# A change to a kernel

A Trainium2 kernel in Tile for eight cores. Each change is traced through the code before it is run; then its result is given, and at the end why.

## The inputs

From the reference program:

~~~python
D_MODEL = 1024
BATCH = 1
SEQ = 256
DEPTH = 2
GRID_W = 64
CTX_LEN = 256
F32 = jnp.float32
EPS = 1e-6
HY_WIDTH = 256
POOL_WINDOWS = (2, 4, 8, 16)
POOL_WIDTH = 256
POOL_GROUP = POOL_WIDTH // len(POOL_WINDOWS)
MLA_HEADS = 8
QK_NOPE = 64
QK_ROPE = 32
V_DIM = 64
Q_LORA = 384
KV_LORA = 256
MLA_WIDTH = MLA_HEADS * V_DIM
D_MIX = HY_WIDTH + POOL_WIDTH + MLA_WIDTH
IN_WIDTH = 3 * HY_WIDTH + POOL_WIDTH + Q_LORA + KV_LORA + QK_ROPE
IN_SPLITS = (3 * HY_WIDTH,
             3 * HY_WIDTH + POOL_WIDTH,
             3 * HY_WIDTH + POOL_WIDTH + Q_LORA,
             3 * HY_WIDTH + POOL_WIDTH + Q_LORA + KV_LORA)
SM_SCALE = (QK_NOPE + QK_ROPE) ** -0.5
ROPE_THETA = 10000.0
Q_BLOCK = 128
SHORT_CONV = 3
FILT_EMB = 33
FILT_BANDS = (FILT_EMB - 1) // 2
FILT_HIDDEN = 64
DECAY_TARGET = 1e-2
FAST_DECAY_PCT = 0.3
SLOW_DECAY_PCT = 1.5
D_FF = 2816
N_EXPERTS = 8
TOP_K = 2
EXPERT_FF = 2816
N_DENSE = (DEPTH + 1) // 2
N_MOE = DEPTH // 2
~~~

The reference program's inputs, by name, type and shape, before any split over the cores:

~~~text
x: bfloat16 [1, 256, 1024]
c: bfloat16 [1, 1024]
ctx: bfloat16 [1, 256, 1024]
c_ctx: bfloat16 [1024]
norm1_g: bfloat16 [2, 1024]
norm2_g: bfloat16 [2, 1024]
w_ada: bfloat16 [2, 1024, 6144]
b_ada: bfloat16 [2, 6144]
w_in: bfloat16 [2, 1024, 1696]
hy_short_w: bfloat16 [2, 3, 768]
hy_short_b: bfloat16 [2, 768]
filt_w1: bfloat16 [2, 33, 64]
filt_b1: bfloat16 [2, 64]
filt_freq1: bfloat16 [2, 64]
filt_w2: bfloat16 [2, 64, 64]
filt_b2: bfloat16 [2, 64]
filt_freq2: bfloat16 [2, 64]
filt_w3: bfloat16 [2, 64, 512]
hy_bias: bfloat16 [2, 256]
pool_w: bfloat16 [2, 4, 64, 64]
pool_scale: bfloat16 [2, 256]
q_norm_g: bfloat16 [2, 384]
w_uq: bfloat16 [2, 384, 768]
kv_norm_g: bfloat16 [2, 256]
w_ukv: bfloat16 [2, 256, 1024]
w_out: bfloat16 [2, 1024, 1024]
ffn_wg: bfloat16 [1, 1024, 2816]
ffn_wu: bfloat16 [1, 1024, 2816]
ffn_wd: bfloat16 [1, 2816, 1024]
moe_router: bfloat16 [1, 1024, 8]
moe_wg: bfloat16 [1, 8, 1024, 2816]
moe_wu: bfloat16 [1, 8, 1024, 2816]
moe_wd: bfloat16 [1, 8, 2816, 1024]
final_g: bfloat16 [1024]
~~~

## The kernel

This version passes the check below. Parts that the changes do not touch are left out, as marked.

~~~python
import math
import numpy as np
import ml_dtypes
import concourse.bass as bass
from concourse import mybir
from concourse.kernels.custom_comms import mesh
BF = mybir.dt.bfloat16
FH = mybir.dt.float16
F32 = mybir.dt.float32
AF = mybir.ActivationFunctionType
ALU = mybir.AluOpType
AX = mybir.AxisListType
GRP = [list(range(8))]
SH = ("core_a", "core_b", "hbm")
EPS = 1e-6
D = 1024
L = 256
FF = 2816
FS = 352
INW = 1696
SCALE = 96 ** -0.5
def input_shard_spec():
# ... lines 23 to 36 left out
def chan(core):
    return [128 * h + 16 * core + p for h in range(2) for p in range(16)]
def make_tables():
# ... lines 40 to 51 left out
    for w in (2, 4, 8, 16):
        m = np.zeros((L, L))
        for tt in range(L):
            lo, hi = max(tt - w // 2, 0), min(tt + w // 2, L)
            m[lo:hi, tt] = 1.0 / (hi - lo)
            m[tt, tt] -= 1.0
# ... lines 58 to 74 left out
    col = np.tile(np.arange(64), 4)
# ... lines 76 to 86 left out
    for r in range(8):
        for dup in range(2):
            kpt[r, 32 * dup:32 * dup + 32, 0, 0:32] = cos32[:, 32 * r:32 * r + 32]
            kpt[r, 32 * dup:32 * dup + 32, 0, 32:64] = 1.0
            kpt[r, 32 * dup:32 * dup + 32, 1, 0:32] = sin32[:, 32 * r:32 * r + 32]
    pos = np.arange(L, dtype=np.float32)
    tt = (pos / np.float32(L - 1))[:, None]
    w = (np.float32(2.0 * math.pi) * pos[:, None] / np.float32(L)).astype(np.float32)
    f = np.linspace(1e-4, 15, 16).astype(np.float32)[None]
    fw = (f * w).astype(np.float64)
# ... lines 97 to 99 left out
    iota = np.tile(np.arange(256.0)[None], (128, 1))
# ... lines 101 to 107 left out
def kernel(tc, ins, outs):
    nc = tc.nc
    V, S, T, G = nc.vector, nc.scalar, nc.tensor, nc.gpsimd
# ... lines 111 to 117 left out
    SYNC = mybir.DependencyInfo(mybir.DependencyClass.Sync, mybir.DependencyReason.DATA)
    NOSY = mybir.DependencyInfo(mybir.DependencyClass.NoSync, mybir.DependencyReason.SCHED_ONLY)
    chain = []
    gates = []
    def wdma(out, in_, depth=2):
        i = nc.sync.dma_start(out=out, in_=in_)
        if len(chain) >= depth:
            tc.add_manual_dep(i.ins, chain[-depth].ins.name, SYNC, reason="prefetch depth")
        while gates:
            tc.add_manual_dep(i.ins, gates.pop().ins.name, SYNC, reason="prefetch window")
        chain.append(i)
        return i
    def gate(inst):
        gates.append(inst)
    import contextlib
    st = contextlib.ExitStack()
    with st:
        mp = st.enter_context(tc.sbuf_pool(name="main", bufs=1))
        slab = st.enter_context(tc.sbuf_pool(name="slab", bufs=1))
        pp = st.enter_context(tc.psum_pool(name="ps", bufs=8))
        O_FFN, O_WIN, O_WO1, O_WO2, O_WG = 24576, 41984, 69120, 85504, 89600
        cnt = [0]
        def sl(shape, dt, off, nm):
            cnt[0] += 1
            return slab.tile(shape, dt, offset=off, name=f"{nm}_{cnt[0]}", tag=f"{nm}_{cnt[0]}")
        zones = {"st": [O_WG + 53248, O_WG + 65536], "mx": [0, 16384], "m2": [21504, 24576]}
        zpos = {}
        def zt(zone, shape, dt, nm):
            a, b = zones[zone]
            o = zpos.get(zone, a)
            n = int(np.prod(shape[1:])) * (4 if dt == F32 else 2)
            n = (n + 31) // 32 * 32
            assert o + n <= b, (zone, nm, o + n - b)
            zpos[zone] = o + n
            return sl(shape, dt, o, nm)
        def PS(dt=F32, n=512):
            return pp.tile([128, n], dt, name="psb", tag="psb")
        def mt(shape, dt, tag):
            return mp.tile(shape, dt, name=tag, tag=tag)
        def preload(name, after):
            i = S.preload_act_table_set(name)
            tc.add_manual_dep(i.ins, after.ins.name, NOSY, reason="table after last use")
            return i
        LE = "natural_log_exp_and_others"
        SI = "silu_and_others"
# ... lines 163 to 166 left out
        for l in range(2):
            ada.append(sl([128, 8, 768], BF, 0 if l == 0 else O_WG + 40960, "ada"))
        for h in range(4):
            wdma(ada[0][:, 2 * h:2 * h + 2, :], ins["w_ada"][0, 256 * h:256 * h + 256].rearrange("(k p) f -> p k f", p=128), 8)
# ... lines 171 to 184 left out
        win = {}
        def load_win(l, h0, h1, depth=2):
            if l not in win:
                win[l] = sl([128, 8, INW], BF, O_WIN, "win")
            for h in range(h0, h1):
                wdma(win[l][:, h, :], ins["w_in"][l, 128 * h:128 * h + 128], depth)
# ... lines 191 to 211 left out
        nc.scalar.dma_start(out=cp[:], in_=d_cp[bass.ds(pid_c, 1)].rearrange("a p f -> (a p) f"))
        load_win(0, 0, 8, 5)
        wdma(chh[:], d_ch[:])
        dcy = cp[:, 0:128].rearrange("p (a f c) -> p a f c", a=2, f=2)
# ... lines 216 to 232 left out
        def load_wo(l):
            w1 = sl([96, 8, 1024], BF, O_WO1, "wo1")
            w2 = sl([128, 2, 1024], BF, O_WO2, "wo2")
            wsrc = ins["w_out"][l]
            for h in range(2):
                wdma(w1[0:64, 4 * h:4 * h + 4], wsrc[512 + 256 * h:768 + 256 * h].rearrange("(r p) d -> p r d", p=64))
            for h in range(2):
                wdma(w1[64 + 16 * h:80 + 16 * h], wsrc[128 * h:128 * h + 128].rearrange("(r p) d -> p r d", p=16))
            for h in range(2):
                wdma(w2[64 * h:64 * h + 64], wsrc[256 + 128 * h:384 + 128 * h].rearrange("(b d) f -> d b f", b=2))
            wo[l] = (w1, w2)
        def load_ada1():
            for h in range(4):
                wdma(ada[1][:, 2 * h:2 * h + 2], ins["w_ada"][1, 256 * h:256 * h + 256].rearrange("(k p) f -> p k f", p=128))
        ffn = sl([128, 8704], BF, O_FFN, "ffn")
        fwg = ffn[:, 0:2816].rearrange("p (k f) -> p k f", k=8)
        fwu = ffn[:, 2816:5632].rearrange("p (k f) -> p k f", k=8)
        fwd = ffn[:, 5632:8704].rearrange("p (k f) -> p k f", k=3)
        def load_ffn():
            for w, nm in ((fwg, "ffn_wg"), (fwu, "ffn_wu")):
                for h in range(2):
                    wdma(w[:, 4 * h:4 * h + 4], ins[nm][0, 512 * h:512 * h + 512].rearrange("(k p) f -> p k f", p=128))
            wdma(fwd[:, 0:2, :], ins["ffn_wd"][0, 0:256].rearrange("(k p) f -> p k f", p=128))
            wdma(fwd[0:96, 2, :], ins["ffn_wd"][0, 256:352])
        wgc, wuc = [], []
        def load_gu(c):
            for z, (nm, lst) in enumerate((("moe_wg", wgc), ("moe_wu", wuc))):
                w = sl([128, 8, 256], BF, (O_WG if c < 8 else O_WIN - 65536) + 4096 * (2 * c + z), nm)
                wdma(w[:], ins[nm][0, 0].rearrange("(k p) f -> p k f", p=128)[:, :, 256 * c:256 * c + 256])
                lst.append(w)
        wd = []
        def load_wd(off, n0, n1):
            for a in range(n0, n1, 2):
                w = sl([128, 2, 1024], BF, off + 2048 * (a - n0), "wd")
                wdma(w[:], ins["moe_wd"][0, 0, 128 * a:128 * a + 256].rearrange("(k p) f -> p k f", p=128))
                for z in range(2):
                    wd.append(w[:, z])
        ps = PS(BF)
# ... lines 271 to 278 left out
        V.tensor_tensor(out=csb[:, 1], in0=csv, in1=csb[:, 0], op=ALU.subtract)
        badaT = vec1[:, 16:28].rearrange("p (l i) -> p l i", l=2)
        ps = PS(BF)
# ... lines 282 to 285 left out
        def ada_mod(l):
# ... lines 287 to 292 left out
            pv = ps[:, 0:24].rearrange("p (i h s) -> p i h s", i=6, h=2)
            V.tensor_tensor(out=t0[:], in0=pv[:, :, 0, :], in1=badaT[:, l].unsqueeze(2).to_broadcast([128, 6, 2]), op=ALU.add)
            V.tensor_tensor(out=m[:], in0=t0[:], in1=pv[:, :, 1, :], op=ALU.add)
            mall = mt([128, 8, 12], F32, f"modT{l}")
            modT.append(mall[:].rearrange("p r (i s) -> p (r i) s", i=6))
            return mall, m
        def exchange(items):
            with tc.collective(replica_groups=GRP, shared_outs=[o for o, *_ in items], sems=len(items)) as cc:
                incs = []
                for sem, (o, i, kind, pat) in zip(cc.sems, items):
                    incs.append(cc.remote_dma_broadcast_einops(o, i, remote_sem=sem, **{kind: pat}))
                for sem, inc, it in zip(cc.sems, incs, items):
                    cc.wait_inc(sem, inc, acquire=[it[0]])
        AG = "R p f -> S p R f"
# ... lines 307 to 335 left out
        ps = PS(BF, 1024)
# ... lines 337 to 345 left out
        def rstd(pssl, n, w):
            S.activation(lnT[:, 0:w], pssl, AF.Ln, bias=epst[:], scale=1.0 / n)
            S.activation(rsT[:, 0:w], lnT[:, 0:w], AF.Exp, scale=-0.5)
        def mkAB(l, g0, m0, tag, vec=None):
            A = mt([128, 8, 2], F32, tag)
            gv = (vec2 if vec is None else vec)[:, g0:g0 + 8].unsqueeze(2).to_broadcast([128, 8, 2])
            V.scalar_tensor_tensor(out=A[:], in0=modT[l][:, 8 * m0 + 8:8 * m0 + 16, :], scalar=1.0, in1=gv, op0=ALU.add, op1=ALU.mult)
            return A[:], modT[l][:, 8 * m0:8 * m0 + 8, :]
        def v4(ap, ns):
            return ap[:, :, 0:32 * ns].rearrange("p k (s i) -> p k s i", s=ns)
        def b4(ap, ns):
            return ap[:, :, 0:ns].unsqueeze(3).to_broadcast([128, 8, ns, 32])
        def sumsq(ns):
            w = 32 * ns
            S.activation(sqT[:, :, 0:w], xT[:, :, 0:w], AF.Square)
            ps = PS()
            for k in range(8):
                T.matmul(ps[:, 0:w], lhsT=oneb, rhs=sqT[:, k, 0:w], start=(k == 0), stop=(k == 7))
            rstd(ps[:, 0:w], 1024.0, w)
        def norm_mod(A, B, ns, outp):
            w = 32 * ns
            sumsq(ns)
            V.tensor_tensor(out=v4(t1T, ns), in0=v4(xT, ns), in1=b4(A, ns), op=ALU.mult)
            for h in range(2):
                ks = slice(4 * h, 4 * h + 4)
                V.tensor_tensor(out=t1T[:, ks, 0:w], in0=t1T[:, ks, 0:w], in1=rsT[:, 0:w].unsqueeze(1).to_broadcast([128, 4, w]), op=ALU.mult)
                last = V.tensor_tensor(out=v4(outp, ns)[:, ks], in0=v4(t1T, ns)[:, ks], in1=b4(B, ns)[:, ks], op=ALU.add)
            return last
        def resid(src, l, m, ns, mul=16.0, ks=slice(0, 8)):
            gt = modT[l][:, 8 * m:8 * m + 8, :]
            V.scalar_tensor_tensor(out=v4(t1T, ns)[:, ks], in0=src, scalar=mul, in1=b4(gt, ns)[:, ks], op0=ALU.mult, op1=ALU.mult)
            w = 32 * ns
            return V.tensor_tensor(out=xT[:, ks, 0:w], in0=xT[:, ks, 0:w], in1=t1T[:, ks, 0:w], op=ALU.add)
        w1f = zt("st", [33, 128], F32, "w1f")
        V.tensor_copy(w1f[:], w1b[:])
# ... lines 381 to 389 left out
        MAGIC = 12582912.0
        def sinlayer(psrc, i):
            V.tensor_scalar(out=fq[:, 2 * i:2 * i + 1], in0=vecB[:, 17 + 2 * i:18 + 2 * i], scalar1=I2P, scalar2=None, op0=ALU.mult)
            V.tensor_scalar(out=fa[:], in0=psrc, scalar1=vecB[:, 16 + 2 * i:17 + 2 * i], scalar2=fq[:, 2 * i:2 * i + 1], op0=ALU.add, op1=ALU.mult)
            V.tensor_scalar(out=fb[:], in0=fa[:], scalar1=MAGIC, scalar2=None, op0=ALU.add)
            V.tensor_scalar(out=fb[:], in0=fb[:], scalar1=MAGIC, scalar2=None, op0=ALU.subtract)
            V.tensor_tensor(out=fa[:], in0=fa[:], in1=fb[:], op=ALU.subtract)
            return S.activation(hdn[:], fa[:], AF.Sin, scale=2 * math.pi * (1 - 1e-7))
        ps = PS()
        T.matmul(ps[:, 0:256], lhsT=w1f[:], rhs=featT[0:33, :], start=True, stop=True)
        sinlayer(ps[:, 0:256], 0)
        ps = PS()
        T.matmul(ps[:, 0:256], lhsT=w2f[:], rhs=hdn[:], start=True, stop=True)
        lastsin = sinlayer(ps[:, 0:256], 1)
        preload(LE, lastsin)
        HRE = mt([128, 2, 2, 2, 32], F32, "HRE")
        HIM = mt([128, 2, 2, 2, 32], F32, "HIM")
        ps = PS(BF)
# ... lines 408 to 410 left out
        def filters():
            ps = PS()
            for th in range(2):
                T.matmul(ps[:, 128 * th:128 * th + 128], lhsT=hdn[:, 128 * th:128 * th + 128], rhs=w3f[:], start=True, stop=True)
            hf = zt("st", [128, 2, 2, 64], F32, "hf")
            for l in range(2):
# ... lines 417 to 420 left out
            for th in range(2):
                T.matmul(ps[:, 0:128], lhsT=oneb, rhs=hab[:, 128 * th:128 * th + 128], start=(th == 0), stop=(th == 1))
            T.matmul(ps[:, 128:192], lhsT=oneb[0:1, :], rhs=hbr[:], start=True, stop=True)
            nrm = mt([128, 2, 2, 32], F32, "nrm")
            hbb = mt([128, 2, 32], F32, "hbb")
            V.tensor_copy(nrm[:].rearrange("p a b c -> p (a b c)"), ps[:, 0:128])
            V.tensor_scalar(out=hbb[:].rearrange("p a b -> p (a b)"), in0=ps[:, 128:192], scalar1=1.0 / 256, scalar2=None, op0=ALU.mult)
            rn = mt([128, 2, 32], F32, "rn")
            V.tensor_tensor(out=rn[:], in0=nrm[:, :, 0, :], in1=nrm[:, :, 1, :], op=ALU.add)
            V.reciprocal(rn[:], rn[:])
            V.tensor_scalar(out=rn[:], in0=rn[:], scalar1=1.0 / 256, scalar2=None, op0=ALU.mult)
            hsd = zt("st", [128, 2, 2, 2, 32], FH, "hsd")
            V.tensor_tensor(out=hsd[:, 0], in0=hf[:, :, :, 0:32], in1=hf[:, :, :, 32:64], op=ALU.add)
            V.tensor_tensor(out=hsd[:, 1], in0=hf[:, :, :, 32:64], in1=hf[:, :, :, 0:32], op=ALU.subtract)
            ps = PS()
# ... lines 436 to 441 left out
            for l in range(2):
                rb = rn[:, l].unsqueeze(1).to_broadcast([128, 2, 32])
                bb = hbb[:, l].unsqueeze(1).to_broadcast([128, 2, 32])
                V.tensor_tensor(out=HRE[:, l, 0], in0=pv[:, 0, :, l, :], in1=rb, op=ALU.mult)
                V.tensor_tensor(out=HRE[:, l, 0], in0=HRE[:, l, 0], in1=bb, op=ALU.add)
                V.tensor_copy(HRE[:, l, 1], HRE[:, l, 0])
                V.tensor_tensor(out=HIM[:, l, 0], in0=pv[:, 1, :, l, :], in1=rb, op=ALU.mult)
# ... lines 449 to 454 left out
        def evac(o, i):
            evn[0] += 1
            if evn[0] % 2:
                S.copy(o, i)
            else:
                V.tensor_copy(o, i)
        def mixing(l, ns, cb1, cb2):
# ... lines 462 to 465 left out
            A, B = mkAB(l, gl, 0, f"A1_{l}", vecB)
            hT = mt([128, 8, 64], FH, "hT")
            W = win[l]
# ... lines 469 to 473 left out
            norm_mod(A, B, 2, hT)
            agr = sl([128, 8, 5, 64], FH, 16384, "agr")
            kT = zt("mx", [128, 8, 64], FH, "kT")
            u = mt([128, 8, w], FH, f"u{ns}")
            psm = PS()
            for j in range(5):
                for k in range(8):
                    T.matmul(psm[:, 64 * j:64 * j + 64], lhsT=W[:, k, 1024 + 128 * j:1152 + 128 * j], rhs=hT[:, k, :], start=(k == 0), stop=(k == 7))
            sq5 = mt([128, 5, 64], BF, "sq5")
            S.activation(sq5[:].rearrange("p a b -> p (a b)"), psm[:, 0:320], AF.Square)
            psk = PS()
            for j in range(2):
                for k in range(8):
                    T.matmul(psk[0:64, 64 * j:64 * j + 64], lhsT=wk2[:, k, 64 * j:64 * j + 64], rhs=hT[:, k, :], start=(k == 0), stop=(k == 7))
            pss = PS()
            for j in range(3):
                T.matmul(pss[:, 0:64], lhsT=oneb, rhs=sq5[:, j, :], start=(j == 0), stop=(j == 2))
            for j in range(2):
                T.matmul(pss[:, 64:128], lhsT=oneb, rhs=sq5[:, 3 + j, :], start=(j == 0), stop=(j == 1))
            rq = zt("mx", [128, 2, 64], F32, "rq")
            lq = zt("mx", [128, 2, 64], F32, "lq")
            S.activation(lq[:, 0], pss[:, 0:64], AF.Ln, bias=epst[:], scale=1.0 / 384)
            S.activation(lq[:, 1], pss[:, 64:128], AF.Ln, bias=epst[:], scale=1.0 / 256)
            S.activation(rq[:], lq[:], AF.Exp, scale=-0.5)
            ags = mt([128, 5, 64], FH, "ags")
            for j in range(5):
                gcol = 40 + 3 * l + j if j < 3 else 46 + 2 * l + j - 3
                V.scalar_tensor_tensor(out=ags[:, j], in0=psm[:, 64 * j:64 * j + 64], scalar=vec2[:, gcol:gcol + 1], in1=rq[:, 0 if j < 3 else 1], op0=ALU.mult, op1=ALU.mult)
            kp = mt([64, 64], FH, "kp")
            kpa = mt([64, 2, 64], F32, "kpa")
            V.tensor_tensor(out=kpa[:], in0=psk[0:64, 0:128].rearrange("p (a t) -> p a t", a=2), in1=kpt[0:64], op=ALU.mult)
            V.tensor_tensor(out=kp[:], in0=kpa[:, 0], in1=kpa[:, 1], op=ALU.add)
            hsrc = mt([128, 8, w], FH, f"hsrc{ns}")
            for h in range(2):
                psh = PS()
                for j4 in range(4):
                    j = 4 * h + j4
                    for k in range(8):
                        T.matmul(psh[:, w * j4:w * j4 + w], lhsT=W[:, k, 128 * j:128 * j + 128], rhs=hT[:, k, 0:w], start=(k == 0), stop=(k == 7))
                S.copy(hsrc[:, 4 * h:4 * h + 4].rearrange("p j t -> p (j t)"), psh[:, 0:4 * w])
            if l == 0:
                filters()
            exchange([
                (agr[:].rearrange("p r a t -> p r (a t)"), ags[:].rearrange("p a t -> p (a t)"), "repeat", AG),
                (kT[64:128], kp[:], "repeat", AG),
                (u[:], hsrc[:], "rearrange", "R (S p) j t -> S (j p) R t"),
            ])
            psq = PS()
            for j in range(3):
                T.matmul(psq[:, 0:512], lhsT=wq[l][:, j, :], rhs=agr[:, :, j, :], start=(j == 0), stop=(j == 2))
            psn = PS()
            for j in range(2):
                T.matmul(psn[0:64, 0:512], lhsT=wkv[l][:, j, 0:64], rhs=agr[:, :, 3 + j, :], start=(j == 0), stop=(j == 1))
            qT = zt("mx", [128, 2, 8, 32], FH, "qT")
            gate(V.tensor_tensor(out=qT[:].rearrange("p s r i -> p r s i"), in0=psq[:, 0:512].rearrange("p (r s i) -> p r s i", r=8, s=2), in1=tab.rearrange("p (r s i) -> p r s i", r=8, s=2), op=ALU.mult))
            cb1()
            S.copy(kT[0:64].rearrange("p r t -> p (r t)"), psn[0:64, 0:512])
            kTv = kT[:].rearrange("p r (s i) -> p s r i", s=2)
            ysrc = mt([96, 8, w], FH, f"ysrc{ns}")
            grp = []
            for s in range(ns):
                for qt in range(2):
                    kst = [1, 0] if s == 0 else [1]
                    nk = 256 * len(kst)
                    pss = PS()
                    for n, s2 in enumerate(kst):
                        T.matmul(pss[:, 256 * n:256 * n + 256], lhsT=qT[:, s].rearrange("p r i -> p (r i)")[:, 128 * qt:128 * qt + 128], rhs=kTv[:, s2], start=True, stop=True)
                    grp.append((s, qt, nk, pss))
            ckT = zt("mx", [128, 2, 2, 8, 32], FH, "ckT")
            for j in range(2):
                V.tensor_copy(ckT[:, j], agr[:, :, 3 + j, :].rearrange("p r (s i) -> p s r i", s=2))
            psv = PS()
            for s in range(2):
                for th in range(2):
                    o = (2 * s + th) * 64
                    for j in range(2):
                        T.matmul(psv[:, o:o + 64], lhsT=ckT[:, j, s].rearrange("p r i -> p (r i)")[:, 128 * th:128 * th + 128], rhs=wkv[l][:, j, 64:128], start=(j == 0), stop=(j == 1))
            vv = mt([128, 2, 2, 64], FH, "vv")
            P = {}
            for s, qt, nk, pss in grp:
                nm = mt([128, 1], F32, f"nm{s}{qt}")
                V.tensor_reduce(out=nm[:], in_=pss[:, 0:nk], axis=AX.X, op=ALU.max, negate=True)
                p = zt("mx", [128, nk], FH, f"P{s}{qt}")
                rs = mt([128, 1], F32, f"rs{s}{qt}")
                S.activation(p[:], pss[:, 0:nk], AF.Exp, bias=nm[:], accum_out=rs[:])
                V.reciprocal(rs[:], rs[:])
                V.tensor_scalar(out=p[:], in0=p[:], scalar1=rs[:], scalar2=0.0625, op0=ALU.mult, op1=ALU.mult)
                P[s, qt] = p
            S.copy(vv[:].rearrange("p a b c -> p (a b c)"), psv[:, 0:256])
            S.copy(up[:, 0:ns, 1:257].rearrange("p s (r i) -> p r s i", r=8), u[:].rearrange("p r (s i) -> p r s i", s=ns))
            uc = zt("mx", [96, 2, 256], F32, "uc")
            cw = vec2[:, 58 + 4 * l:62 + 4 * l]
            S.activation(uc[:, 0:ns], up[0:96, 0:ns, 1:257], AF.Identity, scale=cw[0:96, 1:2], bias=cw[0:96, 3:4])
            V.scalar_tensor_tensor(out=uc[:, 0:ns], in0=up[0:96, 0:ns, 0:256], scalar=cw[0:96, 0:1], in1=uc[:, 0:ns], op0=ALU.mult, op1=ALU.add)
            V.scalar_tensor_tensor(out=uc[:, 0:ns], in0=up[0:96, 0:ns, 2:258], scalar=cw[0:96, 2:3], in1=uc[:, 0:ns], op0=ALU.mult, op1=ALU.add)
            zT = mt([32, 2, 256], FH, "zT")
            pT = mt([128, 2, 256], FH, "pT")
            S.copy(pT[96:128, 0:ns].rearrange("p s (r i) -> p r s i", r=8), u[96:128].rearrange("p r (s i) -> p r s i", s=ns))
            psp = PS(FH, 1024)
            for s in range(ns):
                for th in range(2):
                    n = 32 * (2 * s + th)
                    T.transpose(psp[:, n:n + 32], pT[96:128, s, 128 * th:128 * th + 128], idh[96:128, 96:128])
            pv = psp[:, 0:64 * ns].rearrange("p (s a c) -> p s a c", s=ns, a=2)
            for h in range(2):
                S.copy(pz[:, h, 0:ns, :, 16 * h:16 * h + 16], pv[:, :, :, 16 * h:16 * h + 16])
            psd = PS()
            for s in range(ns):
                for n in range(4):
                    T.matmul(psd[0:32, 256 * s:256 * s + 256], lhsT=pz[:, n // 2, s, n % 2, :], rhs=mband[:, n // 2, n % 2, :], start=(n == 0), stop=(n == 3))
            psrc = mt([32, 8, w], FH, f"psrc{ns}")
            for s in range(ns):
                evac(psrc[:, :, 32 * s:32 * s + 32], psd[0:32, 256 * s:256 * s + 256].rearrange("p (r i) -> p r i", r=8))
            prc = mt([32, 8, w], FH, f"prc{ns}")
            yrc = mt([96, 8, w], FH, f"yrc{ns}")
            V.tensor_tensor(out=zT[0:32, 0:ns], in0=uc[32:64, 0:ns], in1=uc[64:96, 0:ns], op=ALU.mult)
            zr = zt("m2", [128, 2, 2, 32], FH, "zr")
            psz = PS(FH, 1024)
            for s in range(ns):
                for th in range(2):
                    n = 32 * (2 * s + th)
                    T.transpose(psz[:, n:n + 32], zT[0:32, s, 128 * th:128 * th + 128], idh[0:32, 0:32])
            V.tensor_copy(zr[:, :, 0:ns].rearrange("p a s c -> p s a c"), psz[:, 0:64 * ns].rearrange("p (s a c) -> p s a c", s=ns, a=2))
            for s in range(ns):
                kst = [1, 0] if s == 0 else [1]
                nk = 256 * len(kst)
                PT = zt("mx", [128, 2 * len(kst), 256], FH, f"PT{s}")
                for qt in range(2):
                    pst = PS(FH, 1024)
                    for n in range(nk // 128):
                        T.transpose(pst[:, 128 * n:128 * n + 128], P[s, qt][:, 128 * n:128 * n + 128], idh)
                    evac(PT[:, :, 128 * qt:128 * qt + 128], pst[:, 0:nk].rearrange("p (n q) -> p n q", q=128))
                pso = PS()
                for n in range(nk // 128):
                    T.matmul(pso[0:64, 0:256], lhsT=vv[:, kst[n // 2], n % 2], rhs=PT[:, n, :], start=(n == 0), stop=(n == nk // 128 - 1))
                evac(ysrc[0:64, :, 32 * s:32 * s + 32], pso[0:64, 0:256].rearrange("p (r i) -> p r i", r=8))
            psf = PS()
            nz = 32 * ns
            for c2 in range(2):
                for fh in range(2):
                    o = (2 * c2 + fh) * nz
                    for th in range(2):
                        T.matmul(psf[:, o:o + nz], lhsT=cfw[:, th, c2, 128 * fh:128 * fh + 128], rhs=zr[:, th, 0:ns].rearrange("p s c -> p (s c)"), start=(th == 0), stop=(th == 1))
            Y = zt("m2", [128, 4, 2, 32], FH, "Y")
            y1 = zt("m2", [128, 4, 2, 32], F32, "y1")
            y2 = zt("m2", [128, 4, 2, 32], F32, "y2")
            fv = psf[:, 0:4 * nz].rearrange("p (f s c) -> p f s c", f=4, s=ns)
            hre = HRE[:, l].rearrange("p a f c -> p (a f) c")
            him = HIM[:, l].rearrange("p a f c -> p (a f) c")
            def hb(ap):
                return ap.unsqueeze(2).to_broadcast([128, ap.shape[1], ns, 32])
            V.tensor_tensor(out=y1[:, :, 0:ns], in0=fv, in1=hb(hre), op=ALU.mult)
            V.tensor_tensor(out=y2[:, 0:2, 0:ns], in0=fv[:, 2:4], in1=hb(him[:, 0:2]), op=ALU.mult)
            V.tensor_tensor(out=y2[:, 2:4, 0:ns], in0=fv[:, 0:2], in1=hb(him[:, 2:4]), op=ALU.mult)
            V.tensor_tensor(out=Y[:, :, 0:ns], in0=y1[:, :, 0:ns], in1=y2[:, :, 0:ns], op=ALU.add)
            psy = PS()
            for s in range(ns):
                for n in range(4):
                    T.matmul(psy[64:96, 256 * s:256 * s + 256], lhsT=Y[:, n, s, :], rhs=civ[:, n % 2, n // 2, :], start=(n == 0), stop=(n == 3))
            for s in range(ns):
                V.scalar_tensor_tensor(out=ysrc[64:96, :, 32 * s:32 * s + 32], in0=uc[0:32, s].rearrange("p (r i) -> p r i", r=8), scalar=0.0625, in1=psy[64:96, 256 * s:256 * s + 256].rearrange("p (r i) -> p r i", r=8), op0=ALU.mult, op1=ALU.mult)
            A2A = "R P S F -> S P R F"
            exchange([(prc[:], psrc[:], "rearrange", A2A), (yrc[:], ysrc[:], "rearrange", A2A)])
            psl = PS()
            for b2 in range(2):
                for r4 in range(4):
                    R = 4 * b2 + r4
                    T.matmul(psl[:, w * b2:w * b2 + w], lhsT=pwl[l][:, R].rearrange("p a d -> p (a d)"), rhs=prc[:, R, :], start=(r4 == 0), stop=(r4 == 3))
            yp = mt([128, 2, w], FH, f"yp{ns}")
            for b2 in range(2):
                V.tensor_scalar(out=yp[:, b2], in0=psl[:, w * b2:w * b2 + w], scalar1=vec2[:, 50 + 2 * l + b2:51 + 2 * l + b2], scalar2=0.0625, op0=ALU.mult, op1=ALU.mult)
            w1, w2 = wo[l]
            for hh in range(2):
                pso = PS()
                for m4 in range(4):
                    m = 4 * hh + m4
                    for n in range(10):
                        if n < 8:
                            mm = T.matmul(pso[:, w * m4:w * m4 + w], lhsT=w1[:, n, 128 * m:128 * m + 128], rhs=yrc[:, n], start=(n == 0), stop=False)
                        else:
                            mm = T.matmul(pso[:, w * m4:w * m4 + w], lhsT=w2[:, n - 8, 128 * m:128 * m + 128], rhs=yp[:, n - 8], start=False, stop=(n == 9))
                        if hh == 0 and m4 == 0 and n == 0:
                            gate(mm)
                            cb2()
                last = resid(pso[:, 0:4 * w].rearrange("p (k s i) -> p k s i", k=4, s=ns), l, 2, ns, ks=slice(4 * hh, 4 * hh + 4))
            return last
        def w1_0():
            load_wo(0)
            load_ffn()
        def w2_0():
            load_win(1, 0, 4)
        mixing(0, 2, w1_0, w2_0)
        A, B = mkAB(0, 16, 3, "A2_0")
        hT = mt([128, 8, 64], FH, "hT")
        preload(SI, norm_mod(A, B, 2, hT))
        hall = sl([128, 8, 8, 64], FH, 0, "hall")
        exchange([
            (hall[:].rearrange("p r k t -> p r (k t)"), hT[:].rearrange("p k t -> p (k t)"), "repeat", AG),
        ])
        acts = []
        for m, (f0, f1) in enumerate(((0, 128), (128, 256), (256, 352))):
            n = f1 - f0
            pg, pu = PS(), PS()
            for k in range(8):
                mm = T.matmul(pg[0:n, :], lhsT=fwg[:, k, f0:f1], rhs=hall[:, :, k, :], start=(k == 0), stop=(k == 7))
                if m == 0 and k == 0:
                    gate(mm)
                    load_win(1, 4, 8)
                    load_ada1()
                    for c in range(3):
                        load_gu(c)
            for k in range(8):
                T.matmul(pu[0:n, :], lhsT=fwu[:, k, f0:f1], rhs=hall[:, :, k, :], start=(k == 0), stop=(k == 7))
            sg = sl([128, 512], F32, 19456 + 2048 * (m % 2), "sg")
            silu = S.activation(sg[0:n, :], pg[0:n, :], AF.Silu)
            a = sl([128, 512], FH, 16384 + 1024 * m, "act")
            V.scalar_tensor_tensor(out=a[0:n, :], in0=sg[0:n, :], scalar=0.0625, in1=pu[0:n, :], op0=ALU.mult, op1=ALU.mult)
            acts.append((a, n))
        preload(LE, silu)
        rss = [sl([128, 8, 4, 64], FH, 8192 + 4096 * h, "rss") for h in range(2)]
        rsd = [sl([128, 8, 4, 64], FH, 4096 * h, "rsd") for h in range(2)]
        for d in range(8):
            ps = PS()
            for m, (a, n) in enumerate(acts):
                T.matmul(ps[:, :], lhsT=fwd[0:n, m, 128 * d:128 * d + 128], rhs=a[0:n, :], start=(m == 0), stop=(m == 2))
            evac(rss[d // 4][:, :, d % 4, :], ps[:, :].rearrange("p (r t) -> p r t", r=8))
        def fl(t):
            return t[:].rearrange("p r k t -> p r (k t)")
        mall1, m1 = ada_mod(1)
        exchange([(fl(rsd[h]), fl(rss[h]), "rearrange", "R P S F -> S P R F") for h in range(2)] + [(mall1[:], m1[:].rearrange("p i s -> p (i s)"), "repeat", AG)])
        for h in range(2):
            ps = PS()
            for r in range(8):
                T.matmul(ps[:, 0:256], lhsT=idh, rhs=rsd[h][:, r].rearrange("p k t -> p (k t)"), start=(r == 0), stop=(r == 7))
            last = resid(ps[:, 0:256].rearrange("p (k s i) -> p k s i", k=4, s=2), 0, 5, 2, ks=slice(4 * h, 4 * h + 4))
        gate(last)
        load_wd(O_FFN, 0, 6)
        load_gu(3)
        def w1_1():
            load_wo(1)
            load_gu(4)
            load_gu(5)
        def w2_1():
            load_gu(6)
            load_gu(7)
        last = mixing(1, 1, w1_1, w2_1)
        A, B = mkAB(1, 24, 3, "A2_1")
        h2f = sl([128, 8, 64], F32, 19456, "h2f")
        norm_mod(A, B, 1, h2f)
        h2b = mt([128, 8, 32], FH, "h2b")
        V.tensor_copy(h2b[:], h2f[:, :, 0:32])
        rwf = mt([128, 8, 8], F32, "rwf")
        V.tensor_copy(rwf[:], rwb[:])
        ps = PS()
        for k in range(8):
            T.matmul(ps[0:32, 0:8], lhsT=h2f[:, k, 0:32], rhs=rwf[:, k, :], start=(k == 0), stop=(k == 7))
        lg = mt([32, 8], F32, "lg")
        V.tensor_copy(lg[:], ps[0:32, 0:8])
        m8 = mt([32, 8], F32, "m8")
        V.max(m8[:], lg[:])
        nm1 = mt([32, 1], F32, "nm1")
        V.tensor_scalar(out=nm1[:], in0=m8[:, 0:1], scalar1=-1.0, scalar2=None, op0=ALU.mult)
        ex = mt([32, 8], F32, "ex")
        preload(SI, S.activation(ex[:], lg[:], AF.Exp, bias=nm1[:]))
        sm = mt([32, 1], F32, "sm")
        V.scalar_tensor_tensor(out=ex[:], in0=lg[:], scalar=m8[:, 1:2], in1=ex[:], op0=ALU.is_ge, op1=ALU.mult)
        V.reduce_sum(sm[:], ex[:], axis=AX.X)
        V.reciprocal(sm[:], sm[:])
        cmb = mt([32, 8], F32, "cmb")
        V.tensor_scalar(out=cmb[:], in0=ex[:], scalar1=sm[:], scalar2=None, op0=ALU.mult)
        ps = PS(FH, 1024)
        for k in range(8):
            T.transpose(ps[0:32, 128 * k:128 * k + 128], h2b[:, k, :], idh)
        htk = sl([32, 1024], FH, 21504, "htk")
        S.copy(htk[:], ps[0:32, 0:1024])
        call = mt([128, 2, 8], F32, "call")
        hgt = sl([128, 2, 1024], FH, 0, "hgt")
        TK = "R p f -> S (R p) f"
        exchange([(call[:, j], cmb[16 * j:16 * j + 16], "repeat", TK) for j in range(2)] + [(hgt[:, j], htk[16 * j:16 * j + 16], "repeat", TK) for j in range(2)])
        cw2 = mt([128, 2, 8], F32, "cw2")
        gate(V.tensor_tensor(out=cw2[:], in0=call[:], in1=sel.unsqueeze(1).to_broadcast([128, 2, 8]), op=ALU.mult))
        for c in range(8, 11):
            load_gu(c)
        load_wd(O_FFN + 6 * 2048, 6, 8)
        load_wd(O_WO1, 8, 16)
        load_wd(O_WO2, 16, 18)
        col = mt([128, 2], F32, "col")
        V.reduce_sum(col[:], cw2[:], axis=AX.X)
        msk = mt([128, 2], F32, "msk")
        V.tensor_scalar(out=msk[:], in0=col[:], scalar1=0.0, scalar2=None, op0=ALU.is_gt)
        mskb = mt([128, 2], BF, "mskb")
        V.tensor_copy(mskb[:], msk[:])
        ps = PS()
        T.matmul(ps[:, 0:1], lhsT=utb, rhs=mskb[:, 0:1], start=True, stop=True)
        T.matmul(ps[:, 1:2], lhsT=utb, rhs=mskb[:, 1:2], start=True, stop=False)
        T.matmul(ps[:, 1:2], lhsT=oneb, rhs=mskb[:, 0:1], start=False, stop=True)
        T.matmul(ps[:, 2:4], lhsT=oneb, rhs=mskb[:], start=True, stop=True)
        pos = mt([128, 4], F32, "pos")
        V.tensor_copy(pos[:], ps[:, 0:4])
        Gm = mt([128, 2, 256], BF, "Gm")
        for j in range(2):
            V.tensor_scalar(out=Gm[:, j], in0=iota, scalar1=pos[:, j:j + 1], scalar2=msk[:, j:j + 1], op0=ALU.is_equal, op1=ALU.mult)
        nei = mt([1, 1], mybir.dt.int32, "nei")
        V.tensor_tensor(out=nei[:], in0=pos[0:1, 2:3], in1=pos[0:1, 3:4], op=ALU.add)
        chl = mt([128, 2, 2], BF, "chl")
        V.tensor_copy(chl[:, :, 0], col[:])
        V.tensor_tensor(out=chl[:, :, 1], in0=col[:], in1=chl[:, :, 0], op=ALU.subtract)
        def gather(b, off):
            hg = sl([128, 8, 128], FH, off, "hg")
            for h in range(2):
                ps = PS()
                for kk in range(4):
                    for j in range(2):
                        T.matmul(ps[:, 128 * kk:128 * kk + 128], lhsT=hgt[:, j, 512 * h + 128 * kk:512 * h + 128 * kk + 128], rhs=Gm[:, j, 128 * b:128 * b + 128], start=(j == 0), stop=(j == 1))
                evac(hg[:, 4 * h:4 * h + 4].rearrange("p a b -> p (a b)"), ps[:, :])
            return hg
        def gate_up(act, hg, c, wg_, wu_):
            ps = PS()
            for z in range(2):
                for k in range(8):
                    T.matmul(ps[:, 128 * z:128 * z + 128], lhsT=wg_[:, k, 128 * z:128 * z + 128], rhs=hg[:, k, :], start=(k == 0), stop=(k == 7))
            for z in range(2):
                for k in range(8):
                    T.matmul(ps[:, 256 + 128 * z:384 + 128 * z], lhsT=wu_[:, k, 128 * z:128 * z + 128], rhs=hg[:, k, :], start=(k == 0), stop=(k == 7))
            sg = mt([128, 256], F32, f"sgm{c % 2}")
            S.activation(sg[:], ps[:, 0:256], AF.Silu)
            V.tensor_tensor(out=act[:, 2 * c:2 * c + 2].rearrange("p a b -> p (a b)"), in0=sg[:], in1=ps[:, 256:512], op=ALU.mult)
        def down(act, eo, b, n):
            ps = PS()
            for f in range(22):
                T.matmul(ps[:], lhsT=act[:, f, :], rhs=wd[f][:, 512 * n:512 * n + 512], start=(f == 0), stop=(f == 21))
            V.tensor_scalar(out=eo[:, 512 * n:512 * n + 512], in0=ps[:], scalar1=gsl[:, b:b + 1], scalar2=None, op0=ALU.mult)
        hg = gather(0, 4096)
        eo2 = sl([128, 1024], BF, 21504, "eo2")
        V.memset(eo2[:], 0.0)
        GT = mt([128, 2, 256], BF, "GT")
        ps = PS(BF, 1024)
        for stt in range(2):
            for j in range(2):
                T.transpose(ps[:, 256 * stt + 128 * j:256 * stt + 128 * j + 128], Gm[:, j, 128 * stt:128 * stt + 128], idb)
        V.tensor_copy(GT[:].rearrange("p a b -> p (a b)"), ps[:, 0:512])
        ps = PS()
        for stt in range(2):
            for j in range(2):
                T.matmul(ps[:, 2 * stt:2 * stt + 2], lhsT=Gm[:, j, 128 * stt:128 * stt + 128], rhs=chl[:, j, :], start=(j == 0), stop=(j == 1))
        gsl = mt([128, 2], F32, "gsl")
        V.reduce_sum(gsl[:], ps[:, 0:4].rearrange("p (a b) -> p a b", a=2), axis=AX.X)
        act = sl([128, 22, 128], BF, 8192, "eact")
        for c in range(11):
            gate_up(act, hg, c, wgc[c], wuc[c])
        load_wd(O_WG, 18, 20)
        load_wd(O_WG + 4096, 20, 22)
        ne = nc.values_load(nei[0:1, 0:1], min_val=0, max_val=256)
        with tc.If(ne > 128):
            hg2 = gather(1, 6144)
            act2 = sl([128, 22, 128], BF, 13824, "eact2")
            for c in range(1, 11):
                gate_up(act2, hg2, c, wgc[c], wuc[c])
            for nm, w in (("moe_wg", wgc[1]), ("moe_wu", wuc[1])):
                nc.sync.dma_start(out=w[:], in_=ins[nm][0, 0].rearrange("(k p) f -> p k f", p=128)[:, :, 0:256])
            gate_up(act2, hg2, 0, wgc[1], wuc[1])
            for n in range(2):
                down(act2, eo2, 1, n)
        eo = sl([128, 1024], BF, 19456, "eo")
        ys = [sl([128, 8, 4, 32], BF, 4096 + 2048 * h, "ys") for h in range(2)]
        yd = [sl([128, 8, 4, 32], BF, 2048 * h, "yd") for h in range(2)]
        for n in range(2):
            down(act, eo, 0, n)
            for kk in range(4):
                k = 4 * n + kk
                ps = PS()
                T.matmul(ps[:, 0:256], lhsT=eo2[:, 128 * k:128 * k + 128], rhs=GT[:, 1, :], start=True, stop=False)
                T.matmul(ps[:, 0:256], lhsT=eo[:, 128 * k:128 * k + 128], rhs=GT[:, 0, :], start=False, stop=True)
                evac(ys[n][:, :, kk, :].rearrange("p r (j i) -> p j r i", j=2), ps[:, 0:256].rearrange("p (j r i) -> p j r i", j=2, r=8))
        exchange([(fl(yd[h]), fl(ys[h]), "rearrange", "R P S F -> S P R F") for h in range(2)])
        for h in range(2):
            ps = PS()
            for r in range(8):
                T.matmul(ps[:, 0:128], lhsT=idb, rhs=yd[h][:, r].rearrange("p k t -> p (k t)"), start=(r == 0), stop=(r == 7))
            resid(ps[:, 0:128].rearrange("p (k s i) -> p k s i", k=4, s=1), 1, 5, 1, 1.0, ks=slice(4 * h, 4 * h + 4))
        sumsq(1)
        xo = mt([128, 8, 32], BF, "xo")
        V.tensor_tensor(out=t1T[:, :, 0:32], in0=xT[:, :, 0:32], in1=vec2[:, 32:40].unsqueeze(2).to_broadcast([128, 8, 32]), op=ALU.mult)
        V.tensor_tensor(out=xo[:], in0=t1T[:, :, 0:32], in1=rsT[:, 0:32].unsqueeze(1).to_broadcast([128, 8, 32]), op=ALU.mult)
        ps = PS(BF, 1024)
        for k in range(8):
            T.transpose(ps[0:32, 128 * k:128 * k + 128], xo[:, k, :], idb)
        ot = sl([32, 1024], BF, 8192, "ot")
        V.tensor_copy(ot[:], ps[0:32, 0:1024])
        fin = sl([128, 2, 1024], BF, 10240, "fin")
        exchange([(fin[:, j], ot[16 * j:16 * j + 16], "repeat", TK) for j in range(2)])
        ov = out[0].rearrange("(r j p) d -> j r p d", r=8, j=2)
        for j in range(2):
            (nc.sync if j == 0 else nc.scalar).dma_start(out=ov[j], in_=fin[:, j])
~~~

## The check

Each version is built for the chip and then run in the instruction-level simulator with its race detector on. The run must end, and the outputs must be finite and agree with the reference within bounds. A version can fail by a data race, a semaphore race, a deadlock, NaN or inf, wrong values, a read of memory that it has not written, or a refusal by the build. The simulator fills memory that was never written with NaN and refuses most reads of bytes that still belong to an earlier tile. Tile gives a tile its slot at its first write; tiles of one tag take their slots in the order in which the code first writes them, while other ready work may be reordered; a deadlock over slots is found when the kernel is built.

## Change 1, to the kernel above

~~~diff
--- before.py
+++ after.py
@@ -661,7 +661,7 @@
             load_wo(0)
             load_ffn()
         def w2_0():
-            load_win(1, 0, 4)
+            load_gu(0)
         mixing(0, 2, w1_0, w2_0)
         A, B = mkAB(0, 16, 3, "A2_0")
         hT = mt([128, 8, 64], FH, "hT")
@@ -678,10 +678,9 @@
                 mm = T.matmul(pg[0:n, :], lhsT=fwg[:, k, f0:f1], rhs=hall[:, :, k, :], start=(k == 0), stop=(k == 7))
                 if m == 0 and k == 0:
                     gate(mm)
-                    load_win(1, 4, 8)
                     load_ada1()
-                    for c in range(3):
-                        load_gu(c)
+                    load_win(1, 0, 8)
+                    load_gu(1)
             for k in range(8):
                 T.matmul(pu[0:n, :], lhsT=fwu[:, k, f0:f1], rhs=hall[:, :, k, :], start=(k == 0), stop=(k == 7))
             sg = sl([128, 512], F32, 19456 + 2048 * (m % 2), "sg")
@@ -707,13 +706,14 @@
                 T.matmul(ps[:, 0:256], lhsT=idh, rhs=rsd[h][:, r].rearrange("p k t -> p (k t)"), start=(r == 0), stop=(r == 7))
             last = resid(ps[:, 0:256].rearrange("p (k s i) -> p k s i", k=4, s=2), 0, 5, 2, ks=slice(4 * h, 4 * h + 4))
         gate(last)
-        load_wd(O_FFN, 0, 6)
-        load_gu(3)
+        load_wd(O_FFN, 0, 8)
+        load_gu(2)
         def w1_1():
             load_wo(1)
+            load_gu(3)
             load_gu(4)
+        def w2_1():
             load_gu(5)
-        def w2_1():
             load_gu(6)
             load_gu(7)
         last = mixing(1, 1, w1_1, w2_1)
@@ -754,7 +754,6 @@
         gate(V.tensor_tensor(out=cw2[:], in0=call[:], in1=sel.unsqueeze(1).to_broadcast([128, 2, 8]), op=ALU.mult))
         for c in range(8, 11):
             load_gu(c)
-        load_wd(O_FFN + 6 * 2048, 6, 8)
         load_wd(O_WO1, 8, 16)
         load_wd(O_WO2, 16, 18)
         col = mt([128, 2], F32, "col")
@@ -773,8 +772,17 @@
         Gm = mt([128, 2, 256], BF, "Gm")
         for j in range(2):
             V.tensor_scalar(out=Gm[:, j], in0=iota, scalar1=pos[:, j:j + 1], scalar2=msk[:, j:j + 1], op0=ALU.is_equal, op1=ALU.mult)
-        nei = mt([1, 1], mybir.dt.int32, "nei")
-        V.tensor_tensor(out=nei[:], in0=pos[0:1, 2:3], in1=pos[0:1, 3:4], op=ALU.add)
+        nei = mt([1, 2], mybir.dt.int32, "nei")
+        nef = mt([1, 1], F32, "nef")
+        V.tensor_tensor(out=nef[:], in0=pos[0:1, 2:3], in1=pos[0:1, 3:4], op=ALU.add)
+        V.tensor_scalar(out=nei[:, 1:2], in0=nef[:], scalar1=128.0, scalar2=16.0, op0=ALU.min, op1=ALU.max)
+        V.tensor_copy(nei[:, 0:1], nef[:])
+        gub = [PS() for _ in range(3)]
+        for b_ in gub:
+            V.memset(b_[:], 0.0)
+        nmm = nc.values_load(nei[0:1, 1:2], engines=[mybir.EngineType.PE], min_val=16, max_val=128)
+        shr = nc.tensor.shape_register(0)
+        mvs = nc.tensor.move_shape([shr], [[(1, nmm)]])
         chl = mt([128, 2, 2], BF, "chl")
         V.tensor_copy(chl[:, :, 0], col[:])
         V.tensor_tensor(out=chl[:, :, 1], in0=col[:], in1=chl[:, :, 0], op=ALU.subtract)
@@ -787,14 +795,17 @@
                         T.matmul(ps[:, 128 * kk:128 * kk + 128], lhsT=hgt[:, j, 512 * h + 128 * kk:512 * h + 128 * kk + 128], rhs=Gm[:, j, 128 * b:128 * b + 128], start=(j == 0), stop=(j == 1))
                 evac(hg[:, 4 * h:4 * h + 4].rearrange("p a b -> p (a b)"), ps[:, :])
             return hg
-        def gate_up(act, hg, c, wg_, wu_):
-            ps = PS()
-            for z in range(2):
-                for k in range(8):
-                    T.matmul(ps[:, 128 * z:128 * z + 128], lhsT=wg_[:, k, 128 * z:128 * z + 128], rhs=hg[:, k, :], start=(k == 0), stop=(k == 7))
-            for z in range(2):
-                for k in range(8):
-                    T.matmul(ps[:, 256 + 128 * z:384 + 128 * z], lhsT=wu_[:, k, 128 * z:128 * z + 128], rhs=hg[:, k, :], start=(k == 0), stop=(k == 7))
+        def gate_up(act, hg, c, wg_, wu_, dyn):
+            ps = gub[c % 3] if dyn else PS()
+            for g, w in ((0, wg_), (256, wu_)):
+                for z in range(2):
+                    for k in range(8):
+                        o, i = ps[:, g + 128 * z:g + 128 * z + 128], hg[:, k, :]
+                        if dyn:
+                            o, i = o.shape_from_register(shr), i.shape_from_register(shr)
+                        mm = T.matmul(o, lhsT=w[:, k, 128 * z:128 * z + 128], rhs=i, start=(k == 0), stop=(k == 7))
+                        if dyn:
+                            tc.add_manual_dep(mm.ins, mvs.ins.name, NOSY, reason="shape register")
             sg = mt([128, 256], F32, f"sgm{c % 2}")
             S.activation(sg[:], ps[:, 0:256], AF.Silu)
             V.tensor_tensor(out=act[:, 2 * c:2 * c + 2].rearrange("p a b -> p (a b)"), in0=sg[:], in1=ps[:, 256:512], op=ALU.mult)
@@ -820,7 +831,7 @@
         V.reduce_sum(gsl[:], ps[:, 0:4].rearrange("p (a b) -> p a b", a=2), axis=AX.X)
         act = sl([128, 22, 128], BF, 8192, "eact")
         for c in range(11):
-            gate_up(act, hg, c, wgc[c], wuc[c])
+            gate_up(act, hg, c, wgc[c], wuc[c], True)
         load_wd(O_WG, 18, 20)
         load_wd(O_WG + 4096, 20, 22)
         ne = nc.values_load(nei[0:1, 0:1], min_val=0, max_val=256)
@@ -828,12 +839,13 @@
             hg2 = gather(1, 6144)
             act2 = sl([128, 22, 128], BF, 13824, "eact2")
             for c in range(1, 11):
-                gate_up(act2, hg2, c, wgc[c], wuc[c])
+                gate_up(act2, hg2, c, wgc[c], wuc[c], False)
             for nm, w in (("moe_wg", wgc[1]), ("moe_wu", wuc[1])):
                 nc.sync.dma_start(out=w[:], in_=ins[nm][0, 0].rearrange("(k p) f -> p k f", p=128)[:, :, 0:256])
-            gate_up(act2, hg2, 0, wgc[1], wuc[1])
+            gate_up(act2, hg2, 0, wgc[1], wuc[1], False)
             for n in range(2):
                 down(act2, eo2, 1, n)
+        S.preload_act_table_set(LE)
         eo = sl([128, 1024], BF, 19456, "eo")
         ys = [sl([128, 8, 4, 32], BF, 4096 + 2048 * h, "ys") for h in range(2)]
         yd = [sl([128, 8, 4, 32], BF, 2048 * h, "yd") for h in range(2)]
~~~

### Trace

1. Hunks in order.
 - `w2_0`: `load_win(1, 0, 4)` becomes `load_gu(0)`, touching slab bytes at O_WG.
 - FFN gate block: now `load_ada1()`, `load_win(1, 0, 8)`, `load_gu(1)`.
 - After the layer 0 residual: `load_wd(O_FFN, 0, 8)` and `load_gu(2)`. `w1_1` takes gu 3 and 4, `w2_1` takes 5, 6, 7.
 - After the token exchange: the `wd` 6..8 load is removed.
 - `nei` grows to [1, 2], `nef` is new, three PSUM tiles `gub` are zeroed, a PE register and a shape register are set.
 - `gate_up` gains `dyn`, with register-shaped output and moving operand.
 - The eleven main calls pass True, the calls in the If pass False, and `S.preload_act_table_set(LE)` follows the If.

2. Are the list orders kept? `wgc` and `wuc` are appended per call: 0 (w2_0), 1 (FFN), 2, then 3, 4 (w1_1), 5, 6, 7 (w2_1), then 8, 9, 10. Index c is chunk c. `wd` is appended 0..7, 8..15, 16..17, 18..19, 20..21, so `wd[f]` for f = 0..21 is row block f. Both lists agree with `range(11)` and `range(22)`.

3. Slab bytes for the loads. `load_wd(O_FFN, 0, 8)` makes four tiles of 4096 bytes, 24576 to 40960. `ffn` spans 24576 to 41984, and its last read is `fwd` in the `for d in range(8)` loop, before `gate(last)`. Does layer 1 mixing use the new piece, 36864 to 40960? Its zones end at 16384 and 24576, and `agr` is 16384 to 21504. Nothing printed there meets it, and `load_win` stays at 41984.

4. gu bytes. Chunk 0 is 89600 to 97792, and it is now written during layer 0 mixing. `ada[1]` starts at O_WG + 40960 and zone "st" at O_WG + 53248, so neither overlaps. Any setup tile placed at O_WG would lie in left-out lines, which decide nothing here. Between `w2_0` and the old place of this load, the printed code is the rest of the output projection, `resid`, `mkAB`, `norm_mod` and the exchange of `hT`, none of which reads that area.

5. Chunk 5 (O_WG + 40960 to 49152) and chunk 6 (to 57344) cover `ada[1]` and part of "st". `ada_mod(1)` is called before the reduce exchange of layer 0, and `filters()` ran under `if l == 0`. The loads of 5 and 6 come later in program order, in `w2_1`, so Tile sees the readers first.

6. Is each moved weight in place before its reader? `load_ada1()` precedes `ada_mod(1)`. All eight slices of `win[1]` are loaded before `mixing(1, 1, ...)` takes `W = win[l]`. In the old order `load_win(1, 0, 4)` created the tile; now `load_win(1, 0, 8)` does. The layer 0 reads of the same bytes precede it.

7. Could the prefetch chain close a cycle? `wdma` waits on `chain[-depth]`, always an earlier DMA, and on gate instructions already traced. For `load_gu(0)` the gate is the first output projection matmul, which needs `wo(0)`, loaded in `w1_0` ahead of it. For `load_wd` the gate is `last` of the residual, whose input `ffn` is issued earlier. In layer 1, chunk 5 is gated on a matmul that needs `load_wo(1)`, in `w1_1`. Every wait points backwards.

8. The count. `ps[:, 2:4]` is `oneb` against `mskb`, so `pos[0, 2] + pos[0, 3]` is the number of tokens of this expert, an integer up to 256. `nef` holds it in fp32. `nei[:, 1:2]` is min with 128, then max with 16: 5 gives 16, 70 gives 70, 200 gives 128. `nei[:, 0:1]` is the full count, as `ne` reads it. Both fit their `min_val` and `max_val`, and fp32 holds them exactly. Each word is written before its `values_load`.

9. The shape register. `nmm` is loaded on PE, `move_shape([shr], [[(1, nmm)]])` sets step 1 and count nmm, and each dynamic matmul has an edge to `mvs` with NOSY. Can a matmul run ahead of the move? Move and matmuls are on one engine, so schedule order is enough for a register that is set once; nothing else writes `shr`. Its input is a Python value returned by the load on the same engine. The Trainium skill does not say how a matmul takes a shape register.

10. Columns that the short matmuls leave out. With nmm = 70, each of the four groups in a bank writes 70 columns of its 128-column piece. Columns 70..127 are read by `S.activation(sg[:], ps[:, 0:256], AF.Silu)` and by the product. Who wrote them? `V.memset(b_[:], 0.0)` over all 512 fp32 columns. That is a 4-byte VectorE write to PSUM, which the Trainium skill's PSUM page allows. nmm is the same for every chunk, so c = 0, c = 5 (gub[2]) and c = 10 (gub[1]) all leave these columns zero. Silu(0) times 0 is 0, finite.

11. Do the accumulation bits spoil this? The PSUM page states that a start matmul clears bits over the whole bank and not data. Groups run one after another: z = 0 of the gate finishes k = 7 before z = 1 starts, so a cleared bit belongs to a group that is complete. The memset columns are never accumulated upon. For real tokens the answer equals the full matmul. For slots beyond the count, `Gm` has no matching column and hg is zero, so the full matmul gave zero there also. With a count of 3, columns 3..15 are computed on zeros.

12. Reuse of a bank. Chunk 3 writes gub[0], which chunk 0's activation and `tensor_tensor` read. These are accesses of one tile, so Tile places the wait from PE on ScalarE and VectorE, and the memset precedes the first matmul likewise. The static extent of 128 columns covers any run-time count, at most 128.

13. PSUM slots. `psb` has 8. `gub` holds at most 3 from the memsets to chunk 10. In between come `gather` (two), the `GT` tile and the `gsl` tile, each evacuated at once, leaving at least one slot even with all four live. If the slots go round strictly, gub at k..k+2 and the four at k+3..k+6, the next tiles take k+7 and then k, whose last reader is traced before. The memsets need banks whose earlier tiles all end in traced copies. No ring over slots forms.

14. The If. Its calls use `PS()` with full 128 columns, so the second block does not depend on `shr`. `load_wd(O_WG, 18, 20)` still overwrites only wgc[0] and wuc[0], after chunk 0's matmuls, and chunk 0 is reloaded into `wgc[1]` as before.

15. The table preload. It has no manual edge, unlike the other preloads. Could it precede a Silu and leave the wrong set? It is traced after the If, which Tile schedules as a unit. The Trainium skill says a back-end pass loads the needed set before an activation that lacks it, so an early preload costs time. What follows uses copies, Square, then Ln and Exp, which LE holds.

16. Space: `nef` is one padded small tile and `nei` stays within its padding; growth is tiny.

17. No certain fault was met. The riskiest new access is the activation read of gub columns beyond nmm, closed by `V.memset(b_[:], 0.0)` and the unchanging count. What is left is how the builder treats register-shaped operands, which no printed line turns against the kernel. The forecast is that the version passes.

Verdict before the run: it passes the check (chance of passing: 69 in 100).

### Result

The version was refused by the build.

~~~text
AssertionError: this matmul with shape_from_register operands is refused. Verified on hardware, with 128 partitions in rhs and in out at tile_position (0, 0): bf16 without a perf_mode; fp8 DoubleRow / DoubleRowSwInterleave without is_transpose. Got perf_mode=None, rhs dtype float16, 128 partitions in rhs and 128 in out at (0, 0), is_transpose=false on TRN2
~~~

## Trying a fix

The message refuses a matmul with `shape_from_register` operands: `rhs dtype float16`, `perf_mode=None`. Its other numbers, 128 partitions in rhs and in out at (0, 0), already match the verified form, which without a perf_mode asks for bf16. The rhs is `i`, shaped from `hg[:, k, :]`, and `gather` makes `hg` with dtype `FH`. The plain matmuls before the change accepted that dtype; the line `o, i = o.shape_from_register(shr), i.shape_from_register(shr)` set the refusal off. The weights from `load_gu` are `BF` already. A repair has to give the eleven dynamic calls a bf16 moving operand. The cast belongs in the tile that `evac` writes from fp32 PSUM, since it then needs no extra copy. Only `gather(0, 4096)` feeds shaped matmuls; `hg2` goes with `dyn` False and can stay `FH`.

~~~diff
--- before.py
+++ after.py
@@ -788,5 +788,5 @@
         V.tensor_tensor(out=chl[:, :, 1], in0=col[:], in1=chl[:, :, 0], op=ALU.subtract)
         def gather(b, off):
-            hg = sl([128, 8, 128], FH, off, "hg")
+            hg = sl([128, 8, 128], BF if b == 0 else FH, off, "hg")
             for h in range(2):
                 ps = PS()
~~~

Every shaped matmul then has a bf16 rhs on 128 partitions, as the message asks. Both dtypes take 2 bytes, so the slab tile stays at 4096 to 6144 and no count moves. The new risk is rounding: the first 128 slots of the expert see bf16 inputs, with relative error up to 2^-9, small beside a result that is stored in bf16 anyway. A second fault around the shape register or the preload without an edge may still be hidden. Chance of passing: 77 in 100.

The patched version passed the check.

The run confirms that a bf16 moving operand satisfies the build and that the outputs stay within bounds; it does not measure the rounding error, and the patched version was not run on a chip. The bound given before the run was too small: bf16 keeps 8 significant bits, so rounding to nearest errs by up to 2^-8 in relative terms. That is the same bound as for storing `act` in bf16, not small beside it. The patch cures the fault for the check, with no added order. It gives up float16 precision for the first block's gathered tokens, while `hg2` keeps it. The shape register and the preload hunk were not tested alone, so neither is proven.

## Why change 1 failed

The deciding rule comes from the message: without a perf_mode, the form verified on hardware for a matmul with register-shaped operands has a bf16 moving operand. The kernel before the change held the same `hg`, but its matmuls had fixed shapes, which this rule does not cover.

On a chip. The build refuses this version, so no program exists and nothing reaches a chip.

The trace in hindsight. Step 9 stopped short. It tested only the order of `move_shape` and the matmuls and never set down the dtype of the operand, although `sl([128, 8, 128], FH, off, "hg")` and `FH = mybir.dt.float16` are printed. A float16 moving operand needed a check once the operand form was new. The exact limit stands in the message.

Step 17 named register-shaped operands as what is left, yet forecast a pass because no printed line spoke against them; the form's legality was assumed.

Step 13 says the earlier tiles of the banks the memsets need all end in traced copies; some end in other traced reads, such as the `V.scalar_tensor_tensor` in `resid`, and the count is unaffected. Step 14 lays the overwriting of both `wgc[0]` and `wuc[0]` to `load_wd(O_WG, 18, 20)`; that load covers only `wgc[0]`, and `load_wd(O_WG + 4096, 20, 22)` covers `wuc[0]`, with the same outcome.

To carry over. When a change gives matmul operands a register-held shape, write down the moving operand's dtype from its allocation, the partitions of rhs and out, and the perf_mode, and compare them with the verified forms: bf16 without a perf_mode, or fp8 with DoubleRow or DoubleRowSwInterleave and no is_transpose, each with 128 partitions in both at tile position (0, 0).
